# A change to a kernel

A Trainium2 kernel in raw Bass. Each change is traced through the code before it is run; then its result is given, and at the end why.

## The inputs

From the reference program:

~~~python
D_MODEL = 1024
BATCH = 1
SEQ = 512
DEPTH = 2
CHUNK = 64
N_A = DEPTH // 2
N_B = DEPTH - N_A
CONV_WIDTH = 3
N_HEADS = 16
HEAD_DIM = D_MODEL // N_HEADS
D_FF = -(-8 * D_MODEL // (3 * 256)) * 256
Q_BLOCK = 128
N_MOD = 6
LN_EPS = 1e-5
DEEPNORM_ALPHA = (2.0 * DEPTH) ** 0.25
DEEPNORM_BETA = (8.0 * DEPTH) ** -0.25
DEPTH_2 = 1
MLA_HEADS = 4
QK_NOPE = 128
QK_ROPE = 64
V_HEAD = 128
Q_LORA = 256
KV_LORA = 256
QK_HEAD = QK_NOPE + QK_ROPE
MLA_WIDTH = MLA_HEADS * V_HEAD
HG_HEADS = 4
HG_DK = 128
HG_DV = 128
HG_FDIM = HG_HEADS * HG_DK
HG_WIDTH = HG_HEADS * HG_DV
D_MIX = MLA_WIDTH + HG_WIDTH
D_FF_2 = -(-8 * D_MODEL // (3 * 256)) * 256
PLE_DIM = 256
ROPE_THETA = 10000.0
EPS = 1e-6
IN_SIZES = (Q_LORA, KV_LORA, QK_ROPE, HG_FDIM, HG_FDIM, HG_FDIM, HG_WIDTH, HG_WIDTH)
D_IN = sum(IN_SIZES)
IN_SPLITS = tuple(int(v) for v in np.cumsum(IN_SIZES)[:-1])
_drawn_inputs = setup_inputs
def setup_inputs(seed=0):
    out = dict(first_inputs(seed))
    for name, value in second_inputs(seed + 1).items():
        if name != "x":
            out[name + "_2"] = value
    return out
def setup_inputs(seed=0):
    import zlib
    import numpy as np
    out = dict(_drawn_inputs(seed))
    spreads = {}
    factors = {'b_ada': 3.555,
     'b_ada_kv': 8.0,
     'w_k': 3.313,
     'w_f': 8.0,
     'b_f': 4.729,
     'attn_w_q': 3.316,
     'g_qa_2': 8.0,
     'g_kva_2': 8.0,
     'g_qn_2': 8.0,
     'g_kn_2': 8.0,
     'lb_param_2': 64.0,
     'g_ple_2': 200.0,
     'g_hgo_2': 8.0,
     'g_ffn_2': 7.414,
     'p_2': 3.195,
     'w_ple_gate_2': 4.554,
     'w_ple_proj_2': 3.2}
    for name, (base, spread) in spreads.items():
        noise = np.random.default_rng([zlib.crc32(name.encode()), seed]).standard_normal(out[name].shape)
        drawn = base * np.exp(spread * noise) if base else spread * noise
        out[name] = __import__('jax').numpy.asarray(drawn.astype(out[name].dtype))
    for name, factor in factors.items():
        out[name] = (out[name] * factor).astype(out[name].dtype)
    return out
~~~

## The kernel

This version passes the check below. Parts that the changes do not touch are left out, as marked.

~~~python
from contextlib import ExitStack
from itertools import zip_longest
import numpy as np
import concourse.bass as bass
from concourse import mybir
F32 = mybir.dt.float32
F32R = mybir.dt.float32r
I32 = mybir.dt.int32
ALU = mybir.AluOpType
ACT = mybir.ActivationFunctionType
P = 128
S = 512
D = 1024
DT = D // P
# ... lines 15 to 18 left out
FOX_HEADS, FOX_DIM = 16, 64
MLA_HEADS, NOPE, ROPE = 4, 128, 64
QK_HEAD = NOPE + ROPE
HG_HEADS, CHUNK = 4, 64
NCH = S // CHUNK
MASKED = -1e30
COL = 256
# ... lines 26 to 29 left out
C_IDENT, C_ONES, C_MEAN, C_MASK, C_TRIF, C_TRIB, C_ROT, C_RESET, C_FREQ, C_HALF = 0, 128, 256, 384, 512, 576, 640, 768, 1280, 1281
# ... lines 31 to 67 left out
    def mark(self, signal, *event):
        signal.n += signal.by
        if self.counting:
            self.table[event] = (signal, signal.n)
        return signal.sem, signal.by
# ... lines 73 to 76 left out
    def due(self, seen, *events):
        if self.counting:
            return []
        need = {}
        for event in events:
            if event is not None:
                s, n = self.table[event]
                if n > max(seen.get(s, 0), need.get(s, 0)):
                    need[s] = n
        seen.update(need)
        return [(s.sem, n) for s, n in need.items()]
# ... lines 88 to 99 left out
def program(nc, t, out):
    with ExitStack() as ctx:
        marks = Marks()
        mark, due = marks.mark, marks.due
        signal = lambda name, by=1: marks.counter(ctx.enter_context(nc.semaphore(name)), by)
# ... lines 105 to 114 left out
        bank_full, turned_full, sums_full = signal("bank_full"), signal("turned_full"), signal("sums_full")
        scores_full, values_full = signal("scores_full"), signal("values_full")
        hi_cut, act_moved, act_curve = signal("hi_cut"), signal("act_moved"), signal("act_curve")
        act_operand, act_state = signal("act_operand"), signal("act_state")
        lo_cut, dve_bank, dve_stream = signal("lo_cut"), signal("dve_bank"), signal("dve_stream")
        dve_small, dve_operand, dve_mods = signal("dve_small"), signal("dve_operand"), signal("dve_mods")
# ... lines 121 to 138 left out
        X = tiles(x_home, DT)
        oh, off = at("operand_hi", DT * S, F32R)
        ol = at("operand_lo", DT * S, F32R)[0]
        H_hi, H_lo = tiles(oh, DT), tiles(ol, DT)
        a_home = at("operand_scratch", 2 * DT * S, F32, off)[0]
        A = tiles(a_home, 2 * DT)
# ... lines 145 to 150 left out
        E = tiles(e_home, 22)
# ... lines 152 to 157 left out
        vecs = at("vectors", 256, F32)[0]
        mods = at("modulations", 14 * DT, F32)[0]
        cols, off = at("columns", 256, F32)
        norm_w = at("norm_weights", 4 * DT, F32R, off + 160 * 4)[0][:, :].rearrange("p (k c) -> p k c", c=4)
        c_act = at("c_act", 8, F32)[0]
        diag = at("diagonals", TT * P, F32)[0]
        stat = at("stats", 256, F32)[0]
        lows = at("lower_bounds", 64, F32)[0]
        decay = at("decay", 64, F32)[0]
        B = [ctx.enter_context(nc.psum_tensor(f"bank{i}", [P, S], F32)) for i in range(8)]
        ident, ones, mean_w = (cst[:, c:c + P] for c in (C_IDENT, C_ONES, C_MEAN))
# ... lines 169 to 205 left out
        plan, place_of, where = [], [], {}
# ... lines 207 to 230 left out
        for c0 in span(0, D):
# ... lines 232 to 243 left out
        def put_heads(name, w, first, second):
            n, src = MLA_HEADS * (first + second), w.rearrange("(k p) (h n) -> k p h n", p=P, h=MLA_HEADS)
            pieces = []
# ... lines 247 to 256 left out
        for name, c0 in (("z_fb", Z0 + 2 * 512), ("z_g", Z0 + 4 * 512)):
# ... lines 258 to 263 left out
        CQ, CKV = where["mla_q"][0], where["mla_kv"][0]
        bank_line, four = [], 0
        fox_first, fox_last = where["fox_k"][1], where["fox_v"][-1]
        mla_first, mla_last = where["z_q"][1], where["z_g"][-1]
# ... lines 268 to 282 left out
        def emptied(pos):
# ... lines 284 to 298 left out
        x_total, x_squares = E[12], E[17]
        sq_ring = E[20:22]
        full_ring = E[13:16]
        gate_ring, prod_ring = E[12:16], E[16:20]
        u_ring, conv_ring = E[18:20], E[16:18]
        LN_NAME = ("ln1_g", "ln1_b", 0), ("ln2_g", "ln2_b", 0), ("ln1_g", "ln1_b", DT), ("ln2_g", "ln2_b", DT)
        summed = lambda n: DT if n < 3 else SUMMED
        LN_STREAM = (("conv_out", 1), ("ffn0_down1", 2), ("fox_o", 1), ("ffn1_down1", 2))
        NORM_FIRST = tuple((where[a][0], where[b][n]) for a, b, n in (("ffn0_gate0", "ffn0_up0", 0), ("fox_q", "fox_q", 1),
# ... lines 308 to 314 stand in the diff
                   (("w_ada", 1, 4), ("w_ada", 1, 3)))
        Q, K = G[0:8], G[12:20]
        FOX_PAIRS = FOX_HEADS // 2
        v_nat = [g_home[:, n * S:n * S + D] for n in (8, 10, 20, 22)]
        O_hi, O_lo = G_hi[0:8], G_lo[0:8]
        fox_probs = lambda hh, i: E[4 * hh + i][:, 0:(i + 1) * P]
        fox_fb = lambda p, hh: E[8 + 2 * (p % 2) + hh]
        fox_probt = lambda hh: E[12 + 4 * hh:16 + 4 * hh]
        probt_view = lambda hh: view(e_home, 12 + 4 * hh, TT, S)
        minus_f, pair_raw = E[20], E[0]
# ... lines 325 to 342 left out
        def lin(n):
            FOX.extend(u for _, u in zip(range(n), units))
# ... lines 345 to 382 left out
        UNITS = MLA_HEADS // 2 * TT
# ... lines 384 to 393 left out
        class Scan:
            def __init__(self, way, tiles_, even, odd, n):
                self.way, self.fwd, self.n = way, way == 0, n
                self.kk, self.bs, self.eq, self.ek, self.el, self.am = tiles_
                self.even, self.odd = even, odd
                self.gates = ff if self.fwd else fbw
                self.decay, self.total = decay[:, 16 * n:16 * n + 8], decay[:, 16 * n + 8:16 * n + 16]
                self.last = CHUNK - 1 if self.fwd else 0
                self.mid = CHUNK // 2 - 1 if self.fwd else CHUNK // 2
# ... lines 403 to 416 stand in the diff
        z_units = [("lin", i, b, k) for i in range(mla_first, mla_last + 1) for b in range(2) for k in range(DT)]
        MIXER, units = [], iter(z_units)
        def lin(n):
            MIXER.extend(u for _, u in zip(range(n), units))
        back = {h: [("rec", stage, 1, h) for stage in REC + NORM] for h in range(HG_HEADS)}
        LAG = 6
        def back_slot(n):
            for h in reversed(range(HG_HEADS)):
                if 0 <= n - LAG * h < len(back[h]):
                    MIXER.append(back[h][n - LAG * h])
        slot = 0
# ... lines 428 to 435 stand in the diff
                        MIXER.append(piece)
                elif early:
# ... lines 438 to 443 stand in the diff
        for piece in (("turn", UNITS - 1, 0), ("turn", UNITS - 1, 1), ("values", UNITS - 1), ("out", UNITS - 1)):
            MIXER.append(piece)
            back_slot(slot)
            slot += 1
        mix_units = iter([("mix", c, b, k) for k in range(DT - 2) for c in range(2) for b in range(2)])
        while slot < LAG * (HG_HEADS - 1) + len(back[0]):
            back_slot(slot)
            slot += 1
# ... lines 452 to 455 left out
        def sync_program(e):
            seen = {}
            loaded = {"w": 0, "mod": 0}
            def load_w(i):
                if i >= N or i < loaded["w"]:
                    return
                loaded["w"] += 1
                if i >= 3:
                    for s in due(seen, ("hi", i - 3), ("lo", i - 3)):
                        e.wait_ge(*s)
                for dst, src in plan[i][3]:
                    e.dma_start(dst(w_raw[i % 3]), src).then_inc(*mark(w_landed[i % 3], "w", i))
# ... lines 468 to 499 left out
            for i in range(3):
                load_w(i)
            load_mod(FIRST_STEPS)
            for i in range(N):
                if i == where["z_cq"][0]:
                    for s in due(seen, ("rms_low", 0, DT - 1)):
                        e.wait_ge(*s)
                    e.dma_start(pos_i, t["positions_2"].to_broadcast((P, S))).then_inc(*mark(pos_landed, "pos"))
                    for s in due(seen, ("x_normed", DT - 1), ("rms_full", 0, DT - 1), ("rms_sq", 0, DT - 1)):
# ... lines 509 to 515 stand in the diff
                    for s in due(seen, ("rms_low", 1, DT - 1)):
                        e.wait_ge(*s)
                    e.dma_start(view(e_home, 0, TT, 2 * P), t["p_2"].rearrange("l a (i p) d -> p (l a i) d", p=P)).then_inc(
                        *mark(p_landed, "p"))
                load_w(i + 3)
                if i == where["z_ff"][0]:
                    for s in due(seen, ("keys_moved",)):
                        e.wait_ge(*s)
                    e.dma_start(key_scales.rearrange("h (i p) -> (h i) p", p=P), diag[0:HT, 0:P]).then_inc(*mark(keys_stored, "keys_stored"))
# ... lines 525 to 544 left out
        def tensor_program(e):
            seen = {}
            def mod_sum(seg):
# ... lines 548 to 551 left out
                ins.then_inc(*mark(sums_full, "mod_sum", seg))
# ... lines 553 to 556 left out
            def product(i, hi, lo, hi_of, lo_of, start=True, stop=True, order=None, before=(), tiles_of=None):
                _, kt, n, _ = plan[i]
                wh, wl, pos = w_tile(i, False), w_tile(i, True), place_of[i]
                order = list(order or range(kt))
                for k in order:
                    for b in range(n // P):
                        bank, c = bank_at(pos + b)[:, :], slice(b * P, (b + 1) * P)
                        first, last = start and k == order[0], k == order[-1]
                        for s in due(seen, ("hi", i), hi_of(k), emptied(pos + b) if first else None,
                                     *(before if first else ())):
                            e.wait_ge(*s)
                        e.matmul(bank, wh[:, k, c], hi[k], start=first, stop=False)
                        for s in due(seen, ("lo", i)):
                            e.wait_ge(*s)
                        e.matmul(bank, wl[:, k, c], hi[k], start=False, stop=False)
                        for s in due(seen, lo_of(k)):
                            e.wait_ge(*s)
                        ins = e.matmul(bank, wh[:, k, c], lo[k], start=False, stop=stop and last)
                        if last and stop:
                            ins.then_inc(*mark(bank_full, "full", pos + b))
                        elif last and b == n // P - 1:
                            ins.then_inc(*mark(bank_full, "half", i))
                        elif tiles_of is not None and b == n // P - 1:
                            ins.then_inc(*mark(tile_used, "tile_used", tiles_of, k))
                if tiles_of is not None:
                    marks.table[("tile_used", tiles_of, DT - 1)] = marks.table[("full", pos + n // P - 1)]
                if stop:
                    marks.table[("used", i)] = marks.table[("full", pos + n // P - 1)]
                else:
                    marks.table[("used", i)] = marks.table[("half", i)]
            def product_tokens(i, hi_of, lo_of):
                wh, wl, pos = w_tile(i, False), w_tile(i, True), place_of[i]
# ... lines 589 to 600 left out
            def column_sums(ap, rows_, first, last, bank, c0=0, clear=True):
                for i in range(TT):
                    ins = e.matmul(bank[:, c0 + i:c0 + i + 1], ap[0:rows_, i * P:(i + 1) * P],
                                   cst[0:rows_, C_ONES:C_ONES + 1], start=first and i == 0 and clear, stop=last,
                                   skip_group_check=True)
# ... lines 606 to 610 left out
            def ln_mean(n):
                for s in due(seen, ("ln_pair", n), ("normed", n - 1, DT - 1) if n in (1, 3) else None, ("dev_moved", n - 1) if n else None):
                    e.wait_ge(*s)
                e.matmul(B[4][:, :], mean_w, x_total, start=True, stop=True).then_inc(*mark(sums_full, "ln_mean", n))
            def ln_sums(n):
                parts = [(x_total, x_squares, ("total", n, summed(n) - 1), ("sq_added", n, summed(n) - 1))]
                parts += [(X[d], sq_ring[(d - 1) % 2], ("shifted", n, d), ("sq", n, d)) for d in range(summed(n), DT)]
                for i, (x, x2, x_ready, x2_ready) in enumerate(parts):
                    last = i == len(parts) - 1
                    for s in due(seen, x_ready, (("vecs",), ("centred", 0, DT - 1), ("fox_o_lo", FOX_PAIRS - 1), ("centred", 2, DT - 1))[n]):
                        e.wait_ge(*s)
                    e.matmul(B[6][:, :], mean_w, x, start=i == 0, stop=last)
                    column_sums(x, P, i == 0, last, B[5])
                    for s in due(seen, x2_ready):
                        e.wait_ge(*s)
                    ins = column_sums(x2, P, i == 0, last, B[5], c0=TT, clear=False)
                ins.then_inc(*mark(sums_full, "ln_sums", n))
            def ln_spread(n):
# ... lines 629 to 657 stand in the diff
                    h = c % parts
                    _, kt, _, _ = plan[i]
                    k0 = h * kt
                    product(i, hi[k0:], lo[k0:], lambda k: hi_of(k0 + k), lambda k: lo_of(k0 + k), h == 0, h == parts - 1, order)
                    if c == 2 * parts - 1 and n_ln is not None:
                        ln_mean(n_ln)
            def ffn(name, n_ln, hi_of, lo_of, norm=None):
                for part in range(2):
                    for j, g, u in ffn_chunks(name, part)[0]:
                        if norm is not None and part == 0 and j == 0:
# ... lines 668 to 701 left out
            for k in range(DT):
                wh, wl = (w[:, k * P:(k + 1) * P] for w in (fgate_hi, fgate_lo))
# ... lines 704 to 710 left out
            ins.then_inc(*mark(sums_full, "forget_in"))
# ... lines 712 to 716 left out
            def fox_scores(p, x):
                start = 0
                for i in FOX_TILES[x]:
                    n = (i + 1) * P
                    for hh in range(2):
# ... lines 722 to 724 left out
                        e.matmul(score_bank[hh][:, start:start + n], Q[p][r, i * P:(i + 1) * P], K[p][r, 0:n], start=start == 0, stop=False,
                                 skip_group_check=True)
# ... lines 727 to 761 left out
            def fox_unit(i, b, ks):
                name, pos = plan[i][0], place_of[i] + b
                wh, wl = w_tile(i, False), w_tile(i, True)
                for k in ks:
# ... lines 766 to 775 left out
                    else:
                        bank, c = bank_at(pos)[:, :], slice(b * P, (b + 1) * P)
                        hi, lo = (O_hi, O_lo) if name == "fox_o" else (H_hi, H_lo)
# ... lines 779 to 803 left out
            for d in range(DT):
# ... lines 805 to 807 left out
                ins.then_inc(*mark(sums_full, "rms_sums", 0, d))
            marks.table[("rms_sums", 0)] = marks.table[("rms_sums", 0, DT - 1)]
            def rms_spread(n):
                for s in due(seen, ("diag", "rms", n), (("normed", 3, DT - 1), ("emptied", place_of[where["mix_o"][1]]), ("rms_full", 1, DT - 1))[n]):
                    e.wait_ge(*s)
                spread(B[4], diag).then_inc(*mark(sums_full, "spread", "rms", n))
# ... lines 814 to 819 left out
            def turn_by(x, bank, event, *before):
                for s in due(seen, *before):
                    e.wait_ge(*s)
                e.matmul(bank[:, :], cst[:, C_ROT:C_ROT + P], x, start=True, stop=True).then_inc(*mark(sums_full, *event))
            def latent_sums(half):
# ... lines 825 to 828 left out
                ins.then_inc(*mark(sums_full, "lat_sums", half))
            def latent_spread(half):
                for s in due(seen, ("diag", "lat", half), ("lat_used", 1) if half else ("rms_full", 0, DT - 1)):
                    e.wait_ge(*s)
                spread(B[4], diag).then_inc(*mark(sums_full, "spread", "lat", half))
# ... lines 834 to 844 left out
            column_sums(sq_ring[0], ROPE, True, True, B[5]).then_inc(*mark(sums_full, "kr_sums"))
# ... lines 846 to 848 left out
            def mla_project(n):
                src, x0 = (CQ, 0) if n < 6 else (CKV, 2)
                pos, c = proj_pos(n), (n if n < 6 else n - 6) * P
                wh, wl = w_tile(src, False)[:, :, c:c + P], w_tile(src, True)[:, :, c:c + P]
# ... lines 853 to 859 left out
            def mla_values_in(ti):
                pos, c = place_of[CKV] + TT + ti, slice(ti * P, (ti + 1) * P)
                wh, wl = (w_tile(CKV, x)[:, :, MLA_HEADS * NOPE:] for x in (False, True))
# ... lines 863 to 869 left out
            def mla_norm(n):
# ... lines 871 to 874 left out
                for i in range(TT):
                    sums, picked = (B[6][:, c + i:c + i + TT + 1:TT], cst[:, C_HALF:C_HALF + 2]) if kind == "r" else (B[6][:, c + i:c + i + 1], ones_col)
                    ins = e.matmul(sums, sq_ring[n % 2][:, i * P:(i + 1) * P], picked, start=n == 0 and i == 0, stop=kind != "q",
                                   skip_group_check=True)
                ins.then_inc(*mark(sums_full, "mla_sums", n))
# ... lines 880 to 899 left out
            e.transpose(B[6][0:HT, P:2 * P], mla_r[:, HT:2 * HT], ident).then_inc(*mark(turned_full, "keys_turned"))
# ... lines 901 to 928 left out
            def z_unit(i, b, k):
                pos, c = place_of[i] + b, slice(b * P, (b + 1) * P)
                wh, wl = w_tile(i, False), w_tile(i, True)
# ... lines 932 to 942 left out
            def mix_unit(c, b, k):
                i = where["mix_o"][c]
                bank, cc = bank_at(place_of[i] + b)[:, :], slice(b * P, (b + 1) * P)
                wh, wl = w_tile(i, False), w_tile(i, True)
# ... lines 947 to 953 left out
            def rec_pairs(sc, h):
# ... lines 955 to 964 left out
                for i in range(TT):
                    ins = e.transpose(sc.odd[:, i * P:(i + 1) * P], sc.el[:, i * P:(i + 1) * P], ident)
                ins.then_inc(*mark(turned_full, "rec_turned", w, h))
            def rec_old(sc, h):
                if sc.fwd:
                    return [("fwd_moved", h - 1), ("rec_chain", 0, h - 1)] if h else [("keys_moved",), ("mods", len(SEGS) - 1)]
# ... lines 971 to 978 stand in the diff
                    r = slice(CHUNK * (n % 2), CHUNK * (n % 2) + CHUNK)
                    for s in due(seen, ("rec_kt", w, h), ("hv",), ("rec_am", w, h)):
                        e.wait_ge(*s)
                    e.matmul(sc.bank(n), sc.kk[r, n // 2 * P:(n // 2 + 1) * P], v2[r, n // 2, h * P:(h + 1) * P],
                             start=True, stop=True).then_inc(*mark(values_full, "rec_kv", w, h, n))
            def rec_output(sc, h):
                w = sc.way
                for i in range(TT):
                    c = slice(i * P, (i + 1) * P)
                    for s in due(seen, ("rec_chain", w, h), ("rec_am", w, h), ("rec_eb", w, h)):
# ... lines 989 to 994 left out
                ins.then_inc(*mark(values_full, "rec_out", w, h))
            def rec_finish(n, h):
                sc = scan_of(1, h)
                if n == "norm_sums":
                    for s in due(seen, ("rec_sq", h), ("rec_added", h)):
                        e.wait_ge(*s)
                    column_sums(sc.ek, P, True, True, sc.odd).then_inc(*mark(sums_full, "rec_sums", h))
                if n == "spread":
                    for s in due(seen, ("rec_diag", h), ("rec_var", h)):
                        e.wait_ge(*s)
                    spread(sc.odd, hq[h]).then_inc(*mark(sums_full, "rec_spread", h))
# ... lines 1006 to 1030 left out
            def stream_sums(n):
# ... lines 1032 to 1036 left out
                ins.then_inc(*mark(sums_full, "rms_sums", n))
# ... lines 1038 to 1075 left out
        def scalar_program(e):
            seen = {}
            cuts = [0]
            def cut(i):
                if i >= N or i < cuts[0]:
                    return
                cuts[0] += 1
                n = plan[i][1] * plan[i][2]
                for s in due(seen, ("w", i), ("used", i - 2) if i >= 2 else None, ("lo", i - 2) if i >= 2 else None):
                    e.wait_ge(*s)
                e.activation(w_hi[i % 2][:, 0:n], w_raw[i % 3][:, 0:n], ACT.Copy).then_inc(*mark(hi_cut, "hi", i))
# ... lines 1087 to 1089 left out
            def empty(pos, dst, func, event, *before, scale=1.0):
                for s in due(seen, ("full", pos), *before):
                    e.wait_ge(*s)
                e.activation(dst, bank_at(pos)[:, :], func, scale=scale).then_inc(*mark(act_moved, *event))
                marks.table[("emptied", pos)] = marks.table[event]
            def split(dst, src, event, *before):
                for s in due(seen, *before):
                    e.wait_ge(*s)
                e.activation(dst, src, ACT.Copy).then_inc(*mark(act_operand, *event))
            def operand_hi(event, d, a, b, *before):
                for s in due(seen, *before):
                    e.wait_ge(*s)
                e.activation(H_hi[d], X[d], ACT.Identity, scale=a[:, d:d + 1], bias=b[:, d:d + 1]).then_inc(
# ... lines 1103 to 1109 left out
            def ln_gather(n, d):
                if d == 2:
                    e.preload_act_table_set("sqrt_and_others")
                    if n < 3:
                        for s in due(seen, ("ln_cols", n)):
                            e.wait_ge(*s)
                        e.activation(norm_w[:, :, 0:2], cols[:, 6 * n * DT:(6 * n + 2) * DT].rearrange("p (c k) -> p k c", c=2), ACT.Copy).then_inc(
                            *mark(act_operand, "norm_w_hi", n))
                for i in range(0 if d == 2 else d, d + 1) if d >= 2 else ():
                    dst = x_squares if i == 0 else sq_ring[(i - 1) % 2]
                    square(dst, X[i], ("sq", n, i), ("shifted", n, i), sq_free(n, i))
                    if n < 3:
                        for s in due(seen, ("shifted", n, i), ("ln_cols", n), ("used", LAST_USE[n])):
                            e.wait_ge(*s)
                        e.activation(H_hi[i], X[i], ACT.Identity, scale=col_at(n, 0)[:, i:i + 1]).then_inc(*mark(act_operand, "raw", n, i))
            def ln_root(n):
                for s in due(seen, ("ln_var", n)):
                    e.wait_ge(*s)
                e.activation(stat[:, TT:2 * TT], stat[:, 0:TT], ACT.Sqrt).then_inc(*mark(act_curve, "ln_root", n))
# ... lines 1129 to 1166 left out
            for d in range(DT):
                for s in due(seen, ("x_turned", d)):
                    e.wait_ge(*s)
                e.activation(X[d], B[d % 4][:, :], ACT.Copy).then_inc(*mark(act_moved, "x_moved", d))
# ... lines 1171 to 1174 left out
            for j in range(DT // 2):
                i = where["conv_c"][j]
                take(i)
                for b in range(2):
                    empty(place_of[i] + b, gate_ring[(2 * j + b) % 4], ACT.Copy, ("conv_gate", 2 * j + b),
                          ("conv_u", 2 * j + b - 4) if j >= 2 else ("hlo", "conv", DT - 1))
                take(where["conv_v"][j])
                take(where["conv_b"][j])
                for b in range(2):
                    d = 2 * j + b
# ... lines 1185 to 1192 stand in the diff
                for d in range(DT):
                    operand_hi(("h", "ln", n), d, col_at(n, 0), col_at(n, 1), ("normed", n, d), ("ln_cols", n), ("tile_used", n, d))
                    if d == 2 and gates is not None:
                        for b in range(2):
# ... lines 1197 to 1202 stand in the diff
            for s in due(seen, ("wf_clear",)):
                e.wait_ge(*s)
            e.dma_start(wf_home[:, :, 0:FOX_HEADS], t["w_f"].rearrange("(k p) n -> p k n", p=P)).then_inc(*mark(wf_landed, "wf"))
            for s in due(seen, ("mods", len(SEGS) - 1)):
                e.wait_ge(*s)
            e.dma_start(pair_raw[:, 0:PAIR_COLS], t["constants"][:, C_COLS:C_COLS + PAIR_COLS]).then_inc(*mark(pair_landed, "pair_raw"))
            for j, i in enumerate(where["fox_q"]):
                if j == 2:
                    for s in due(seen, ("wf",), ("ln_sums", 1)):
                        e.wait_ge(*s)
                    e.activation(fgate_hi[:, :], wf_flat, ACT.Copy).then_inc(*mark(act_operand, "fgate_hi"))
# ... lines 1214 to 1230 left out
            e.activation(pair_r[:, :], pair_raw[:, 0:PAIR_COLS], ACT.Copy).then_inc(*mark(act_operand, "pair_masks"))
            def fox_key(j, b):
                empty(place_of[where["fox_k"][j]] + b, K[2 * j + b], ACT.Copy, ("k_moved", 2 * j + b))
            def fox_value_in(j, ti):
# ... lines 1235 to 1237 left out
                e.activation(v_nat[ti][:, j * COL:(j + 1) * COL], bank_at(pos)[:, 0:COL], ACT.Copy).then_inc(*mark(act_moved, "emptied", pos))
# ... lines 1239 to 1253 left out
            def fox_move(p, x):
# ... lines 1255 to 1265 left out
                ins.then_inc(*mark(act_moved, "fox_pt", p, x, 0))
            for step in FOX:
# ... lines 1268 to 1284 left out
                elif step[0] == "values":
# ... lines 1286 to 1288 left out
                    e.activation(O_hi[p], value_bank(p)[:, :], ACT.Copy).then_inc(*mark(act_operand, "fox_o_hi", p))
# ... lines 1290 to 1295 left out
            def rms_root(n, event):
                for s in due(seen, ("rms_var", n)):
                    e.wait_ge(*s)
                e.activation(stat[:, TT:2 * TT], stat[:, 0:TT], ACT.Sqrt).then_inc(*mark(act_curve, event, n))
# ... lines 1300 to 1321 left out
            def latent_root(half):
                for s in due(seen, ("lat_var", half)):
                    e.wait_ge(*s)
                e.activation(stat[:, TT:2 * TT], stat[:, 0:TT], ACT.Sqrt).then_inc(*mark(act_curve, "lat_root", half))
# ... lines 1326 to 1344 left out
            def value_in(j):
                i = where["z_v"][j]
                take(i)
                for ti in range(TT):
# ... lines 1349 to 1351 left out
                    e.activation(v2[:, ti, j * COL:(j + 1) * COL], bank_at(pos)[:, 0:COL], ACT.Copy).then_inc(
# ... lines 1353 to 1406 left out
            def z_out(i, b):
# ... lines 1408 to 1412 left out
                else:
# ... lines 1414 to 1416 left out
                    e.activation(dst[n], dst[n], func).then_inc(*mark(act_moved, event, n))
# ... lines 1418 to 1426 left out
            for step in MIXER:
# ... lines 1428 to 1437 left out
                elif step[0] == "turn" and step[2] == 0:
# ... lines 1439 to 1441 left out
                    e.activation(mla_pt(0), B[4][:, :], ACT.Copy).then_inc(*mark(act_moved, "mla_pt", u, 0))
                elif step[0] == "out":
# ... lines 1444 to 1446 left out
                    e.activation(pair_cols(gh, u), B[5][:, 0:2 * P].rearrange("p (h n) -> p h n", h=2), ACT.Copy).then_inc(
                        *mark(act_operand, "mla_hi", u))
                elif step[0] == "rec":
# ... lines 1450 to 1455 left out
                    elif stage == "mask":
                        for s in due(seen, ("rec_turned", way, h), ("rec_el", way, h)):
                            e.wait_ge(*s)
                        e.activation(sc.kk, sc.odd[:, :], ACT.Copy).then_inc(*mark(act_state, "rec_kt", way, h))
                    elif stage == "added" and sc.fwd:
                        for s in due(seen, ("rec_out", 0, h)):
                            e.wait_ge(*s)
                        e.activation(ff[h], sc.even[:, :], ACT.Copy).then_inc(*mark(act_moved, "fwd_moved", h))
# ... lines 1464 to 1473 left out
            for k in range(2):
                for s in due(seen, ("p_turned", k), ("rms_sums", 2)):
                    e.wait_ge(*s)
                e.activation(full_ring[k], B[6 + k][:, :], ACT.Copy).then_inc(*mark(act_moved, "p_moved", k))
# ... lines 1478 to 1490 left out
            for i in range(TT):
                for s in due(seen, ("o_turned", i, 1), ("used", where["ffn2_down1"][-1])):
                    e.wait_ge(*s)
                e.activation(o_nat[:, i, S:2 * S], B[(2 * i + 1) % 4][:, :], ACT.Copy).then_inc(*mark(act_moved, "o", i, 1))
        def vector_program(e):
            seen = {}
            cuts = [0]
            def cut(i):
                if i >= N or i < cuts[0]:
                    return
                cuts[0] += 1
                n = plan[i][1] * plan[i][2]
                for s in due(seen, ("w", i), ("hi", i), ("used", i - 2) if i >= 2 else None):
                    e.wait_ge(*s)
                e.tensor_tensor(w_lo[i % 2][:, 0:n], w_raw[i % 3][:, 0:n], w_hi[i % 2][:, 0:n].bitcast(F32), ALU.subtract).then_inc(
                    *mark(lo_cut, "lo", i))
            def mod_add(seg):
# ... lines 1508 to 1511 left out
                e.tensor_tensor(mods[:, seg * DT:(seg + 1) * DT], B[7][:, 0:DT], vecs[:, c:c + DT], ALU.add).then_inc(
# ... lines 1513 to 1533 left out
            def small(dst, event, emit_ready, a, s1, op0, s2=None, op1=None):
                for s in due(seen, *emit_ready):
                    e.wait_ge(*s)
                if op1 is None:
                    e.tensor_scalar(dst, a, s1, None, op0).then_inc(*mark(dve_small, *event))
                else:
                    e.tensor_scalar(dst, a, s1, s2, op0, op1).then_inc(*mark(dve_small, *event))
            def pair(dst, event, ready, a, b, op):
                for s in due(seen, *ready):
                    e.wait_ge(*s)
                e.tensor_tensor(dst, a, b, op).then_inc(*mark(dve_small, *event))
# ... lines 1545 to 1559 left out
            def operand_lo(event, d, tag, ring=full_ring, *before):
                for s in due(seen, ("h", *tag, d), ("operand", *tag, d), *before):
                    e.wait_ge(*s)
                e.tensor_tensor(H_lo[d], ring[d % 3], H_hi[d].bitcast(F32), ALU.subtract).then_inc(*mark(dve_operand, *event, d))
            def diagonals(dst, r, event, *ready):
# ... lines 1565 to 1568 left out
                ins.then_inc(*mark(dve_small, *event))
# ... lines 1570 to 1574 left out
            def ln_gather(n, d):
                name = LN_STREAM[n][0]
                if d == 1:
                    for s in due(seen, ("x_added", name, 0), ("x_added", name, 1)):
                        e.wait_ge(*s)
                    e.tensor_tensor(x_total, X[0], X[1], ALU.add).then_inc(*mark(dve_stream, "ln_pair", n))
                for i in range(0 if d == 2 else d, d + 1) if d >= 2 else ():
                    for s in due(seen, ("ln_mean", n), ("x_added", name, i), ("ln_pair", n)):
                        e.wait_ge(*s)
                    e.scalar_tensor_tensor(out=X[i], in0=B[4][:, :], scalar=-D / (2.0 * P), in1=X[i], op0=ALU.mult, op1=ALU.add).then_inc(
                        *mark(dve_stream, "shifted", n, i))
                if d == 2 and n < 3:
                    for s in due(seen, ("norm_w_hi", n)):
                        e.wait_ge(*s)
                    e.tensor_tensor(norm_w[:, :, 2:4], cols[:, 6 * n * DT:(6 * n + 2) * DT].rearrange("p (c k) -> p k c", c=2),
                                    norm_w[:, :, 0:2].bitcast(F32), ALU.subtract).then_inc(*mark(dve_operand, "norm_w", n))
                for i in range(0 if d == 3 else d - 1, d + 1) if d >= 3 and d % 2 and n < 3 else ():
                    for s in due(seen, ("raw", n, i), ("used", LAST_USE[n])):
                        e.wait_ge(*s)
# ... lines 1594 to 1608 stand in the diff
                    e.wait_ge(*s)
                e.tensor_tensor(dst, bank_at(pos)[:, :], inv_dev, ALU.mult).then_inc(*mark(dve_bank, "emptied", pos))
                for s in due(seen, ("emptied", pos), ("mean_dev", n), ("norm_sum", n, x)):
                    e.wait_ge(*s)
                e.scalar_tensor_tensor(out=dst, in0=mean_dev, scalar=norm_a(x, b), in1=dst, op0=ALU.mult, op1=ALU.add).then_inc(
                    *mark(dve_stream, *event))
            def norm_gates(n, name):
                norm_moved(n, 0)
# ... lines 1617 to 1634 left out
            def normalise(n):
# ... lines 1636 to 1641 left out
                def centre(d):
                    for s in due(seen, ("ln_sums", n), ("shifted", n, d)):
                        e.wait_ge(*s)
                    e.tensor_tensor(X[d], X[d], B[6][:, :], ALU.subtract).then_inc(*mark(dve_stream, "centred", n, d))
# ... lines 1646 to 1648 left out
                e.reciprocal(r, r).then_inc(*mark(dve_small, "ln_r", n))
# ... lines 1650 to 1658 left out
                for d in range(DT):
                    for s in due(seen, ("spread", "ln", n), ("centred", n, d)):
                        e.wait_ge(*s)
                    e.tensor_tensor(X[d], X[d], B[4][:, :], ALU.mult).then_inc(*mark(dve_stream, "normed", n, d))
                    if d + 3 < DT:
                        centre(d + 3)
                    if d > 0 and n < 3:
                        operand_lo(("hlo", "ln", n), d - 1, ("ln", n), ln_full, ("tile_used", n, d - 1))
                    if d == 2 and n < 3:
                        if n == 1:
                            norm_queries(n, 0)
                        else:
# ... lines 1671 to 1676 stand in the diff
                        norm_ups(n, f"ffn{n // 2}")
            def residual(name, parts, gate=None, gate_event=None, n_ln=None, x_ready=None):
                for c, i in enumerate(where[name]):
                    take(i)
                    if c == 0 and n_ln is not None and n_ln < 3:
                        ln_columns(n_ln)
                    if c % parts == parts - 1:
                        for b in range(2):
                            d, pos = 2 * (c // parts) + b, place_of[i] + b
                            for s in due(seen, ("full", pos), gate_event, x_ready(d) if x_ready else None):
# ... lines 1687 to 1720 left out
            for b in rowbuf:
                e.memset(b[:, 0:P], 0.0).then_inc(*mark(dve_small, "cleared"))
# ... lines 1723 to 1726 left out
            e.tensor_copy(vecs[:, :], B[6][:, 0:2 * P]).then_inc(*mark(dve_small, "vecs"))
# ... lines 1728 to 1809 left out
            def fox_divide(p, x):
# ... lines 1811 to 1813 left out
                e.reciprocal(stat[:, c:c + n], stat[:, c:c + n]).then_inc(*mark(dve_small, "fox_rs", p, x))
# ... lines 1815 to 1833 left out
            for step in FOX:
# ... lines 1835 to 1849 left out
                else:
# ... lines 1851 to 1853 left out
                    e.tensor_tensor(O_lo[p], value_bank(p)[:, :], O_hi[p].bitcast(F32), ALU.subtract).then_inc(*mark(dve_operand, "fox_o_lo", p))
# ... lines 1855 to 1858 left out
            def rms_root(n):
# ... lines 1860 to 1863 left out
                e.reciprocal(r, r).then_inc(*mark(dve_small, "rms_r", n))
                diagonals(diag, r, ("diag", "rms", n), ("rms_r", n), ("keys_stored",) if n == 1 else None)
            def rms_operand(n, gain, x_ready):
                for d in range(DT + 1):
# ... lines 1868 to 1873 left out
                    if d % 2 == 0 and d > 0:
                        for s in due(seen, ("h", "rms", n, d - 1), ("rms_full", n, d - 1)):
                            e.wait_ge(*s)
                        e.tensor_tensor(H_lo[d - 1], full_ring[(d - 1) % 3], H_hi[d - 1].bitcast(F32), ALU.subtract).then_inc(
# ... lines 1878 to 1917 left out
            e.reciprocal(lsum, lsum).then_inc(*mark(dve_small, "l_inv"))
            pair(low, ("l_low",), [("l_inv",)], le0, lsum, ALU.mult)
            small(oml, ("lower",), [("l_low",)], low, -1.0, ALU.mult, 1.0, ALU.add)
            def latent_root(half):
# ... lines 1922 to 1925 left out
                e.reciprocal(r, r).then_inc(*mark(dve_small, "lat_r", half))
# ... lines 1927 to 1955 left out
            e.tensor_copy(kr_ss, B[5][:, 0:TT]).then_inc(*mark(dve_small, "kr_used"))
# ... lines 1957 to 1980 left out
            e.tensor_copy(diag[0:HT, 0:P], B[6][0:HT, P:2 * P]).then_inc(*mark(dve_small, "keys_moved"))
# ... lines 1982 to 1988 left out
            def rec_sums(sc, h):
# ... lines 1990 to 2028 left out
            def rec_chain(sc, h, k):
# ... lines 2030 to 2055 left out
            def mla_max(u):
# ... lines 2057 to 2066 left out
            def mla_divide(u):
# ... lines 2068 to 2070 left out
                e.reciprocal(mla_rs[:, c], mla_rs[:, c]).then_inc(*mark(dve_small, "mla_rs", u))
# ... lines 2072 to 2267 left out
        for part in (sync_program, tensor_program, scalar_program, vector_program, gpsimd_program):
# ... lines 2269 to 2305 left out
~~~

## The check

Each version is built for the chip and then run in the instruction-level simulator with its race detector on. The run must end, and the outputs must be finite and agree with the reference within bounds. A version can fail by a data race, a semaphore race, a deadlock, NaN or inf, wrong values, a read of memory that it has not written, or a refusal by the build. The simulator fills memory that was never written with NaN and refuses most reads of bytes that still belong to an earlier tile.

## Change 1, to the kernel above

~~~diff
--- before.py
+++ after.py
@@ -308,7 +308,7 @@
                                                                       ("ffn1_gate0", "ffn1_up0", 0)))
         LAST_USE = (where["conv_b"][-1], where["ffn0_up1"][-1], where["fox_v"][-1])
         inv_dev, mean_dev, ln_full = G[10], G[11], G[21:24]
-        norm_raw, norm_sum = stat[:, 216:232], stat[:, 232:240]
+        norm_sum, norm_rows = stat[:, 232:240], E[18][0:4, :]
         norm_a = lambda x, b: norm_sum[:, 4 * x + 2 * b:4 * x + 2 * b + 1]
         norm_b = lambda x, b: norm_sum[:, 4 * x + 2 * b + 1:4 * x + 2 * b + 2]
         LN_SEGS = ((("w_ada", 0, 4), ("w_ada", 0, 3)), (("w_ada", 1, 1), ("w_ada", 1, 0)),
@@ -403,14 +403,14 @@
                 self.order = list(range(NCH)) if self.fwd else list(range(NCH))[::-1]
                 self.tri = C_TRIF if self.fwd else C_TRIB
             def before(self, h):
-                return ((0, h - 1) if h else None) if self.fwd else (None, None, (0, HG_HEADS - 1), (1, 0))[h]
+                return ((0, h - 1) if h else None) if self.fwd else ((0, HG_HEADS - 1), None, None, (1, 0))[h]
             def state(self, h, n):
                 return (self.gates[h] if n < 4 else self.el)[:, n % 4 * P:(n % 4 + 1) * P]
             def bank(self, n):
                 return (self.even, self.odd)[n % 2][:, n // 2 * P:(n // 2 + 1) * P]
         forward = Scan(0, X[0:6], B[6], B[7], 0)
-        backward = [Scan(1, home, B[6 * (h % 2)], B[6 * (h % 2) + 1], 1 + h % 3)
-                    for h, home in enumerate((A[0:6], A[6:12], X[0:6], A[0:6]))]
+        backward = [Scan(1, home, B[6 * (1 - h % 2)], B[6 * (1 - h % 2) + 1], 1 + h % 3)
+                    for h, home in enumerate((X[0:6], A[0:6], A[6:12], X[0:6]))]
         scan_of = lambda way, h: backward[h] if way else forward
         REC = ("logs", "sums", "exps", "operands", "pairs", "mask", "states", "chain", "outputs", "added")
         NORM = ("squares", "norm_sums", "var", "root", "diag", "spread", "scaled", "rounded")
@@ -428,8 +428,8 @@
         for u in range(UNITS):
             early = u < UNITS // 2
             rec = iter([("rec", stage, 0, u) for stage in REC])
-            pieces = (("scores", u), 4, 4, ("turn", u - 1, 0), ("exp", u), 4, ("turn", u - 1, 1), 4, ("divide", u), ("values", u - 1), 4,
-                      ("out", u - 1), 4)
+            pieces = (("scores", u), 3, 3, ("turn", u - 1, 0), ("exp", u), 2, ("turn", u - 1, 1), 3, ("divide", u), ("values", u - 1), 2,
+                      ("out", u - 1), 3)
             for piece in pieces:
                 if isinstance(piece, tuple):
                     if piece[1] >= 0:
@@ -438,6 +438,7 @@
                     lin(piece)
                     MIXER.extend(r for _, r in zip(range(2 if piece is pieces[-1] else 1), rec))
                 else:
+                    lin(6 if slot < 5 else 2)
                     back_slot(slot)
                     slot += 1
             MIXER.extend(rec if early else ())
@@ -509,7 +510,8 @@
                         e.wait_ge(*s)
                     e.dma_start(stream_spill, x_home[:, :]).then_inc(*mark(spill_stored, "spilled"))
                 if i == where["mix_o"][0]:
-                    for s in due(seen, ("spilled",), ("rec_out", 1, 2), ("rec_sums", 2), ("mla_max", UNITS - 1)):
+                    load_w(i + 3)
+                    for s in due(seen, ("spilled",), ("rec_out", 1, 3), ("rec_sums", 3), ("mla_max", UNITS - 1)):
                         e.wait_ge(*s)
                     e.dma_start(x_home[:, :], stream_spill).then_inc(*mark(spill_loaded, "x_back"))
                 if i == where["ffn2_gate0"][0]:
@@ -629,29 +631,38 @@
                 for s in due(seen, ("diag", "ln", n), ("shifted", n, DT - 1)):
                     e.wait_ge(*s)
                 spread(B[4], diag).then_inc(*mark(sums_full, "spread", "ln", n))
-            def norm_columns(n, x):
+            def norm_rows_of(n, x):
                 i = NORM_FIRST[n][x]
                 wh, wl = w_tile(i, False), w_tile(i, True)
+                for s in due(seen, ("hi", i), ("lo", i), ("norm_w", n), ("norm_rows", n, 0) if x else ("norm_rows", n - 1, 1) if n else None):
+                    e.wait_ge(*s)
+                for k in range(DT):
+                    e.matmul(B[7][0:4, COL:2 * COL], norm_w[:, k, :], wh[:, k, :], start=k == 0, stop=False, skip_group_check=True)
+                    ins = e.matmul(B[7][0:2, COL:2 * COL], norm_w[:, k, 0:2], wl[:, k, :], start=False, stop=k == DT - 1, skip_group_check=True)
+                ins.then_inc(*mark(sums_full, "norm_rows_in", n, x))
+            def norm_columns(n, x):
+                for s in due(seen, ("norm_rows", n, x), ("norm_sum", n - 1, x) if n else None):
+                    e.wait_ge(*s)
                 for b in range(2):
-                    c, c0 = slice(b * P, (b + 1) * P), 16 + 8 * x + 4 * b
-                    for s in due(seen, ("hi", i), ("lo", i), ("norm_w", n), ("norm_moved", n - 1, x) if n else None):
-                        e.wait_ge(*s)
-                    for k in range(DT):
-                        e.matmul(B[7][:, c0:c0 + 4], wh[:, k, c], norm_w[:, k, :], start=k == 0, stop=False, skip_group_check=True)
-                        ins = e.matmul(B[7][:, c0:c0 + 2], wl[:, k, c], norm_w[:, k, 0:2], start=False, stop=k == DT - 1, skip_group_check=True)
+                    c0 = 16 + 4 * x + 2 * b
+                    for part in range(2):
+                        ins = e.matmul(B[7][:, c0:c0 + 2], norm_rows[:, x * COL + b * P:x * COL + (b + 1) * P], ident[0:4, 2 * part:2 * part + 2],
+                                       start=part == 0, stop=part == 1, skip_group_check=True)
                 ins.then_inc(*mark(sums_full, "norm_columns", n, x))
             def norm_products(n):
                 i, u = NORM_FIRST[n]
                 raw, raw_lo = (lambda k: ("raw", n, k)), (lambda k: ("raw_lo", n, k))
                 take(i)
-                norm_columns(n, 0)
+                norm_rows_of(n, 0)
                 product(i, H_hi, H_lo, raw, raw_lo, stop=False, order=range(DT - 1))
                 ln_sums(n)
                 product(i, H_hi, H_lo, raw, raw_lo, start=False, order=[DT - 1])
                 take(u)
+                norm_rows_of(n, 1)
+                ln_spread(n)
+                norm_columns(n, 0)
+                product(u, H_hi, H_lo, raw, raw_lo, tiles_of=n)
                 norm_columns(n, 1)
-                ln_spread(n)
-                product(u, H_hi, H_lo, raw, raw_lo, tiles_of=n)
             def residual(name, parts, hi, lo, hi_of, lo_of, n_ln=None, order=None):
                 for c, i in enumerate(where[name]):
                     take(i)
@@ -971,8 +982,8 @@
                 if h >= 2:
                     return [("rec_added", h - 2), ("rec_scaled", h - 2)]
                 if h:
-                    return [("fwd_moved", HG_HEADS - 1), ("rec_chain", 0, HG_HEADS - 1)]
-                return [("emptied", place_of[mla_last]), ("emptied", place_of[mla_last] + 1)]
+                    return [("emptied", place_of[mla_last]), ("emptied", place_of[mla_last] + 1)]
+                return [("fwd_moved", HG_HEADS - 1), ("rec_chain", 0, HG_HEADS - 1)]
             def rec_states(sc, h):
                 w = sc.way
                 for n in range(NCH):
@@ -1185,8 +1196,14 @@
                     split(G_hi[d], conv_ring[d % 2], ("ghi", "conv", d), ("conv_y", d))
             residual("conv_out", 1, 0)
             def ln_operand(n, gates=None):
+                def rows_moved(x):
+                    for s in due(seen, ("norm_rows_in", n, x)):
+                        e.wait_ge(*s)
+                    e.activation(norm_rows[:, x * COL:(x + 1) * COL], B[7][0:4, COL:2 * COL], ACT.Copy).then_inc(*mark(act_moved, "norm_rows", n, x))
+                rows_moved(0)
                 ln_root(n)
                 cut(NORM_FIRST[n][1] + 1)
+                rows_moved(1)
                 for s in due(seen, ("spread", "ln", n)):
                     e.wait_ge(*s)
                 e.activation(inv_dev, B[4][:, :], ACT.Copy).then_inc(*mark(act_moved, "dev_moved", n))
@@ -1197,6 +1214,7 @@
                             for s in due(seen, ("gate_in", gates, b)):
                                 e.wait_ge(*s)
                             e.activation(gate_ring[b], gate_ring[b], ACT.Silu, bias=norm_b(0, b)).then_inc(*mark(act_curve, "gate", gates, b))
+                cut(NORM_FIRST[n][1] + 2)
             ln_operand(0, "ffn0")
             ffn("ffn0", 1, norm=0)
             ln_operand(1)
@@ -1594,15 +1612,9 @@
                     e.scalar_tensor_tensor(out=H_lo[i], in0=X[i], scalar=col_at(n, 0)[:, i:i + 1], in1=H_hi[i].bitcast(F32), op0=ALU.mult,
                                            op1=ALU.subtract).then_inc(*mark(dve_operand, "raw_lo", n, i))
             def norm_moved(n, x):
-                c = slice(8 * x, 8 * x + 8)
                 for s in due(seen, ("norm_columns", n, x)):
                     e.wait_ge(*s)
-                e.tensor_copy(norm_raw[:, c], B[7][:, 16 + 8 * x:24 + 8 * x]).then_inc(*mark(dve_small, "norm_moved", n, x))
-                for s in due(seen, ("norm_moved", n, x)):
-                    e.wait_ge(*s)
-                parts = norm_raw[:, c].rearrange("p (b c) -> p b c", c=4)
-                e.tensor_tensor(norm_sum[:, 4 * x:4 * x + 4].rearrange("p (b c) -> p b c", c=2), parts[:, :, 0:2], parts[:, :, 2:4], ALU.add).then_inc(
-                    *mark(dve_small, "norm_sum", n, x))
+                e.tensor_copy(norm_sum[:, 4 * x:4 * x + 4], B[7][:, 16 + 4 * x:20 + 4 * x]).then_inc(*mark(dve_small, "norm_sum", n, x))
             def norm_out(n, x, b, dst, event):
                 pos = place_of[NORM_FIRST[n][x]] + b
                 for s in due(seen, ("full", pos), ("dev_moved", n), ("ln_sums", n)):
@@ -1671,6 +1683,7 @@
                             norm_gates(n, f"ffn{n // 2}")
                 if n < 3:
                     operand_lo(("hlo", "ln", n), DT - 1, ("ln", n), ln_full, ("tile_used", n, DT - 1))
+                    cut(NORM_FIRST[n][1] + 2)
                     if n == 1:
                         norm_queries(n, 1)
                     else:
~~~

### Trace

1. Inventory of the hunks.
 - 308: `norm_raw` goes; `norm_rows = E[18][0:4, :]` arrives; `norm_sum` keeps stat 232:240.
 - 403: backward scans swap homes (X, A[0:6], A[6:12], X), banks (B6/B7 for even h, B0/B1 for odd h) and `before`.
 - 428/438: `lin` counts fall from 24 to 16 per early unit; `lin(6 if slot < 5 else 2)` is added before `back_slot`.
 - 509: `load_w(i + 3)` moves ahead of the x reload, which now waits for h=3.
 - 629: sums become rows in B[7][0:4, 256:512], then columns in B[7][:, 16:24]; the order in `norm_products` changes.
 - 971: the h=0 and h=1 answers of `rec_old` swap.
 - 1185/1197: ACT gets `rows_moved(0)`, `rows_moved(1)` and a `cut`.
 - 1594/1671: `norm_moved` is one copy; DVE gets a `cut`.

2. Arithmetic of the rows. `norm_w[:, k, :]` is [128, 4], columns hi0, hi1, lo0, lo1. `wh[:, k, :]` is [128, 256], so the result is [4, 256], 1 KiB of one 2 KiB bank. The second matmul adds hi·wl to rows 0 and 1 with `start=False`. Its bits were set at k=0 by the first, so it adds. Rows 2 and 3 hold lo·wh. The terms match the old hi·wh, lo·wh and hi·wl.

3. Arithmetic of the columns. `norm_rows[:, x*256 + b*128 : ...]` is the [4, 128] stationary operand and `ident[0:4, 2*part:2*part+2]` the [4, 2] moving one. Part 0 picks rows 0 and 1, part 1 adds rows 2 and 3. The target column is 16 + 4x + 2b, so x=1, b=1 ends at 24. `norm_moved` copies `16 + 4 * x:20 + 4 * x` into `norm_sum[:, 4 * x:4 * x + 4]`, and `norm_a`/`norm_b` read 4x+2b and 4x+2b+1. The layout agrees. Each group closes before the next start clears the bank's bits, as the Trainium skill's PSUM page requires for accumulation; clearing touches no data.

4. Is E[18] free when ACT writes it? It lies in `u_ring`, `prod_ring` and `fox_probt(1)` (E[16:20]). `rows_moved(0)` waits on `norm_rows_in`, whose matmuls wait on `norm_w`; DVE emits that after `shifted`, which needs x_added of conv_out, ffn0 or fox_o. Those products consume the earlier occupants. `x_squares` is E[17], `sq_ring` E[20:22]; neither touches E[18].

5. Who overwrites E[18] next? Products 0 and 1 of the FFN sit in E[16] and E[17]. Product 2 needs banks filled by PE after `norm_columns(n, 1)`, and matmuls complete in program order by the TensorE page. In FOX, `fox_pt` likewise follows later PE work. That closes the overwrite by these. Both halves are written before their reads: `norm_columns` waits `("norm_rows", n, x)`.

6. Does the chain at one LN cycle? PE: rows 0, product i, ln_sums, product i's last k, rows 1 (waits `norm_rows` n,0), spread, columns 0, product u, columns 1. ACT: rows_moved(0), ln_root, cut(u+1), rows_moved(1), wait for spread. rows_moved(0) needs only rows 0, issued before product i. cut(u+1) needs used(u-1), which is product i. rows_moved(1) needs rows 1, already past. The gates at d=2 need columns 0, now ahead of product u, and `operand_hi` needs `tile_used` of product u. No cycle.

7. The extra `cut(NORM_FIRST[n][1] + 2)`: for ACT it waits w(u+2), used(u) and lo(u). Used(u) comes from product u, and rows 1 read u's weights earlier on PE; `norm_columns` no longer reads weights, so overwriting slot u%2 is safe. DVE's cut waits hi(u+2), which ACT issues after its loop over d=0..7; the loop needs `normed` 7, emitted before DVE reaches its cut. The DVE line cutting u+1 is among those left out.

8. B[7] across engines. ACT `rows_moved(1)` reads B[7][0:4, 256:512]; PE `norm_columns(n, 0)` writes B[7][:, 16:20] after waiting only `norm_rows` n,0 and, if n > 0, `norm_sum` n-1,0. Spread depends on ln_root, not on rows_moved(1), so the two may overlap in one bank and quadrant 0. Likewise `norm_columns(n, 1)` may run beside DVE's `norm_moved(n, 0)`. The bytes are disjoint: 256:512 against 16:20, and 20:24 against 16:20. The PSUM page calls such a pairing a collision on hardware.

9. Does the check reject that pairing? The passing code lets ACT copy B[4] into `inv_dev` and DVE multiply X[d] by B[4], both held, in the printed lines, only by spread, which the same page also counts as a collision. So, if no left-out line orders them, the check does not enforce the hardware rule for two readers. A reader beside a PE write to other bytes is not settled by that. The byte-level hazards are ordered: rows 1 overwrite 256:512 only after `norm_rows` n,0; rows of n+1 wait `norm_rows` n,1; columns wait `norm_sum` n-1,x. This place remains a risk.

10. Backward scans. Order by home: h=0 on X after forward h=3, h=3 on X after h=0; both are in `before`. Decay sections 1, 2, 3, 1 reuse only h0 to h3, covered by (1, 0). Banks: h=0 B6/B7 waits fwd_moved 3 and rec_chain 0,3; h=1 B0/B1 waits both emptied events of mla_last; h=2 and h=3 wait rec_added and rec_scaled of h-2. All consistent.

11. `lin` totals. Old: 4·24 = 96. New: 4·16 = 64, then slots 0 to 4 give 30 and slot 5 gives 2, again 96. h=1, the first user of A (which may share operand space), begins at slot 6, after the last unit. The stage lines that guard the first A writes are left out, so that wait cannot be confirmed. z_g and z_fb order is likewise partly hidden.

12. Sync hunk. `load_w(i + 3)` for mix_o[0] waits hi(i) and lo(i); the later call returns by `i < loaded["w"]`. The reload waits rec_out 1,3 and rec_sums 3, the last X tenant in the same form as h=2 before. Mix chunks 0 and 1 are already loaded, so recurrence does not wait for this queue.

13. Weighing: values, lifetimes and waits follow through every printed hunk. The riskiest new access is the ACT read of B[7] rows beside PE's column writes, closed at byte level by disjoint columns and `("norm_rows", n, x)`; a bank-wide detector would call it a race. The second risk is a hidden guard on A. A pass is the likelier forecast, with a data race as the alternative.

Verdict before the run: it passes the check (chance of passing: 62 in 100).

### Result

The version failed with a data race.

~~~text
PsumBankConflict: PSUM bank conflict (core 0): Activation READ(bank7) and the earlier PE WRITE(bank7) both use PSUM bank 7, partitions 0-31, and nothing orders them: the earlier instruction is PE instruction #948 and engine Activation is only synchronized with PE instructions through #940.
Prior Instruction I-1847 :  PE Matmult out=[dt.float32@bank7_set+18:[[512, 128], [1, 2]]] in=[dt.float32@constants_71_set+2:[[1283, 4], [1, 2]], dt.float32@scratch_63_set+9344:[[11264, 4], [1, 128]]] start_tensor_calc=False stop_tensor_calc=True tile_size=(32, 128) tile_position=(0, 0)  update:S[sums_full]++1
Current Instruction I-11377 : ACT Activation wait:S[sums_full]>=10 out=[dt.float32@scratch_63_set+9472:[[11264, 4], [1, 256]]] in=[dt.float32@bank7_set+256:[[512, 4], [1, 256]], 0, 1, 0] func=ActivationFunctionType.Copy  update:S[act_moved]++1
~~~

## Trying a fix

Step 8 found it: PE #948 is part 1 of `norm_columns(n, 0)`, writing `bank7` at 18, while `rows_moved(1)` reads at 256, ordered only through #940. The columns must wait for both row copies; `norm_columns(n, 1)` also needs `norm_sum` (n, 0), step 8's second pairing.

~~~diff
--- before.py
+++ after.py
@@ -642,5 +642,5 @@
                 ins.then_inc(*mark(sums_full, "norm_rows_in", n, x))
             def norm_columns(n, x):
-                for s in due(seen, ("norm_rows", n, x), ("norm_sum", n - 1, x) if n else None):
+                for s in due(seen, ("norm_rows", n, 1), ("norm_sum", n, 0) if x else None, ("norm_sum", n - 1, x) if n else None):
                     e.wait_ge(*s)
                 for b in range(2):
~~~

ACT finishes both row reads before any column write, and DVE finishes its first column read before the second pair is written. Neither wait should cycle: `rows_moved(1)` needs only rows 1 and `cut`, and DVE reaches `norm_moved(n, 0)` using earlier tiles of product u. The remaining risk is hidden: `mod_sum` also uses `B[7]` and may meet ACT's row reads or DVE's later copy, and left-out guards on `A` are unseen. A pass is somewhat likelier. Chance of passing: 66 in 100.

The patched version passed the check.

The run confirms that both added waits together are race-free and cycle-free in the check; none was tested alone, and the patched version was not run on a chip. The patch cures the fault, giving up the overlap of the second row copy with the first columns. "The columns must wait" is too strong: a free bank would also serve. "`rows_moved(1)` needs only rows 1 and `cut`" omits `ln_root`, ahead of it on ACT.

## Why change 1 failed

The deciding rule, in the message and in the Trainium skill's PSUM page, goes by bank and 32-partition quadrant, so disjoint columns still conflict. Before the change ACT read no norm sums from this bank, and both column groups preceded `ln_spread(n)`, which DVE awaited before its copy. On a chip, accesses that overlapped would, by that page, report an error and mostly return wrong read data; that was not run here.

The trace in hindsight. Step 8 found the exact pair, and steps 9 and 13 then judged it by bytes. Step 9 took two readers of `B[4]`, if no left-out line orders them, as proof that the check does not enforce the bank rule for two readers, admitted that this did not settle a read beside a PE write, then went on to byte ranges. Step 13 closed the risk "at byte level by disjoint columns". Guarding by bank and quadrant, as the PSUM page asks, would have turned step 8 into the finding. If no left-out line orders the printed `B[4]` readers, the check's acceptance of them differs from the page, which counts reads against reads.

Step 8's second pair, `norm_columns(n, 1)` against DVE's `norm_moved(n, 0)`, was also real by that rule, though the message does not report it. The patched version orders it with `("norm_sum", n, 0) if x else None`.

To carry over. When a change adds a second kind of traffic to a PSUM bank, compare every access by one of PE, ACT and DVE with every access by another, reads and writes alike, by bank and 32-partition quadrant. Require that each such pair be ordered, even where the columns are disjoint, or that the two use different banks or quadrants.
